# A change to a kernel

A Trainium2 kernel in raw Bass. Each change is traced through the code before it is run; then its result is given, and at the end why.

## The inputs

From the reference program:

~~~python
D_MODEL = 1024
BATCH = 1
SEQ = 512
DEPTH = 1
CHUNK = 64
HEAD_DIM = 64
CONV_GROUPS = 8
CONV_DIM = CONV_GROUPS * HEAD_DIM
RWKV_HEADS = 8
RWKV_DIM = RWKV_HEADS * HEAD_DIM
MIX_DIM = CONV_DIM + RWKV_DIM
CONV_K = 3
DECAY_RANK = 64
ICLR_RANK = 64
GATE_RANK = 160
D_FF = 2816
RWKV_COLS = 3 * RWKV_DIM + DECAY_RANK + ICLR_RANK + GATE_RANK
IN_COLS = 3 * CONV_DIM + RWKV_COLS
RMS_EPS = 1e-6
GN_EPS = HEAD_DIM * 1e-5
DEPTH_2 = 2
Q_BLOCK = 128
EPS = 1e-6
GLA_HEADS = 4
GLA_DK = 64
GLA_DV = 128
GLA_RANK = 16
GLA_TAU = 16.0
DSA_HEADS = 4
DSA_HD = 128
IDX_HEADS = 8
IDX_HD = 64
TOPK_MAX = 256
DIFF_HEADS = 4
DIFF_HD = 64
BR_W = 512
N_BRANCH = 3
N_IN = int(sum(SIZES))
SPLIT_AT = [int(s) for s in np.cumsum(SIZES)[:-1]]
F32 = jnp.float32
_drawn_inputs = setup_inputs
def setup_inputs(seed=0):
    out = dict(first_inputs(seed))
    for name, value in second_inputs(seed + 1).items():
        if name != "x":
            out[name + "_2"] = value
    return out
def setup_inputs(seed=0):
    import zlib
    import numpy as np
    out = dict(_drawn_inputs(seed))
    spreads = {}
    factors = {'w2': 2.688,
     'a0': 2.822,
     'k_k': 5.236,
     'k_a': 4.63,
     'lnx_w': 5.042,
     'lnx_b': 7.663,
     'post_mix_g': 2.888,
     'pre_ffn_g': 2.881,
     'ffn_conv_b': 4.502,
     'post_ffn_g': 4.039,
     'norm_g_2': 3.809,
     'gla_ba_2': 3.949,
     'gla_norm_g_2': 8.0,
     'dsa_qn_g_2': 8.0,
     'dsa_kn_g_2': 8.0,
     'diff_qn_g_2': 8.0,
     'diff_kn_g_2': 8.0,
     'diff_lq1_2': 4.373,
     'diff_lk1_2': 8.0,
     'diff_lq2_2': 3.369,
     'diff_lk2_2': 8.0}
    for name, (base, spread) in spreads.items():
        noise = np.random.default_rng([zlib.crc32(name.encode()), seed]).standard_normal(out[name].shape)
        drawn = base * np.exp(spread * noise) if base else spread * noise
        out[name] = __import__('jax').numpy.asarray(drawn.astype(out[name].dtype))
    for name, factor in factors.items():
        out[name] = (out[name] * factor).astype(out[name].dtype)
    return out
~~~

## The kernel

This version passes the check below. Parts that the changes do not touch are left out, as marked.

~~~python
import concourse.bass as bass
from concourse import mybir
F32 = mybir.dt.float32
F32R = mybir.dt.float32r
ALU = mybir.AluOpType
ACT = mybir.ActivationFunctionType
AX_X = mybir.AxisListType.X
P = 128
T = 512
D = 1024
TT = T // P
KT = D // P
RMS_EPS = 1e-6
BASE = 16544
PW = 256
PANEL = KT * PW
# ... lines 17 to 25 left out
FT = DFF // P
def numbered(sizes):
    at, out = 0, {}
# ... lines 29 to 38 left out
class Panel:
    def __init__(self, name, pieces, kt, tokens, k0):
        self.name = name
        self.k0 = k0
        self.pieces = pieces
# ... lines 44 to 50 stand in the diff
        self.found = {}
        self.moved = {}
class Engine:
    def __init__(self, steps, name, eng, sems):
        self.steps, self.name, self.eng, self.sems = steps, name, eng, sems
        self.done = sems.get(name)
        self.n, self.covered, self.stage = 0, {}, None
    def key(self, step):
        return step if self.stage is None or step[0] in SHARED else (self.stage, step)
    def counted(self, step):
        self.n += 1
        step = self.key(step)
        assert step not in self.steps.found, step
        self.steps.found[step] = (self.name, self.n)
# ... lines 65 to 68 left out
        step = self.key(step)
        assert step not in self.steps.found, step
        self.steps.found[step] = (name, self.steps.moved[name])
    def at(self, step):
        known = self.steps.known
        return known.found[self.key(step)][1] if known else 0
# ... lines 75 to 77 left out
    def point(self, step):
        known = self.steps.known
        return self.sems[known.found[self.key(step)][0] if known else "pe"], self.at(step)
    def so_far(self):
        return self.n if self.steps.known else 0
    def wait_ge(self, sem, value):
        if self.covered.get(sem.name, 0) < value:
            self.covered[sem.name] = value
            self.eng.wait_ge(sem, value)
# ... lines 87 to 91 left out
        at = [start]
        def take(name, shape, dt=F32):
            n = 4
            for s in shape[1:]:
                n *= s
            t = place(name, shape, dt, at[0])
            at[0] += (n + 31) // 32 * 32
            assert at[0] <= nc.sbuf_usable_end // 32 * 32, (name, at[0])
            return t
        return take, at
    take, at = area(BASE)
    m.raw = take("w_raw", [P, 2, PANEL])
    m.wh = take("w_hi", [P, 2, PANEL], F32R)
    m.wl = take("w_lo", [P, 2, PANEL], F32R)
# ... lines 106 to 118 left out
    m.onesP = take("ones", [P, P])
    m.eps = take("eps", [P, 2])
# ... lines 121 to 124 left out
    take, at = area(m.arena)
# ... lines 126 to 146 left out
    m.S = take("state", [P, 2, JT, CK])
# ... lines 148 to 153 left out
    take, at = area(shared)
# ... lines 155 to 168 left out
    take, at = area(m.low_at)
# ... lines 170 to 174 left out
    take, at = area(shared)
# ... lines 176 to 181 left out
    take, at = area(m.low_at)
# ... lines 183 to 187 left out
    take, at = area(m.BK_at)
# ... lines 189 to 192 left out
    take, at = area(m.APR_at)
# ... lines 194 to 199 left out
    take, at = area(m.arena)
# ... lines 201 to 206 left out
    take, at = area(m.arena)
# ... lines 208 to 215 left out
def constants(pool, m):
    q = pool.eng
    def step(ins, name):
        ins.then_inc(pool.done, 1)
        pool.counted(name)
        pool.wait_ge(pool.sems["pool"], pool.at(name))
    step(q.memset(m.prow[:, :], 0.0), "prow zero")
    step(q.memset(m.ident[:, :], 0.0), "ident 0")
    step(q.affine_select(out=m.ident[:, :], in_=m.ident[:, :], compare_op=ALU.not_equal, fill=1.0, base=0,
                         pattern=[[-1, P]], channel_multiplier=1), "ident")
# ... lines 226 to 244 left out
        step(q.affine_select(out=m.smask_w[:, i, :], in_=m.smask_w[:, i, :], compare_op=ALU.is_ge if i else ALU.is_gt,
                        fill=0.0, base=0, pattern=[[1, P]], channel_multiplier=-1), ("table 15", i))
# ... lines 247 to 252 left out
    for v, b in lower:
        step(q.affine_select(out=v, in_=v, compare_op=ALU.is_ge, fill=0.0, base=-b,
                               pattern=[[-2 * b, P // (2 * b)], [0, b]], channel_multiplier=1), ("table 17", b))
    for v, b in lower:
        step(q.affine_select(out=v, in_=v, compare_op=ALU.is_ge, fill=0.0, base=2 * b - 1,
                               pattern=[[2 * b, P // (2 * b)], [0, b]], channel_multiplier=-1), ("table 18", b))
    for d in range(2):
        hv = slice(CK * d, CK * d + CK)
# ... lines 261 to 266 left out
def split_hi(act, m, g, n):
    act.wait_ge(*act.point(("w raw", g)))
    act.wait_ge(act.done, act.so_far())
    if g >= 2:
# ... lines 271 to 276 stand in the diff
    eng.wait_ge(eng.sems["act"], eng.at(("w hi", g)))
    eng.eng.tensor_tensor(m.wl[:, g % 2, c], m.raw[:, g % 2, c], m.wh[:, g % 2, c].bitcast(F32),
                          ALU.subtract).then_inc(eng.done, 1)
    eng.counted(("w lo", g) if half else ("w lo half", g))
def split_lo(eng, m, g, n):
    eng.wait_ge(eng.done, eng.so_far())
    eng.wait_ge(eng.sems["act"], eng.at(("w hi", g)))
    eng.eng.tensor_tensor(m.wl[:, g % 2, 0:n], m.raw[:, g % 2, 0:n], m.wh[:, g % 2, 0:n].bitcast(F32),
                          ALU.subtract).then_inc(eng.done, 1)
    eng.counted(("w lo", g))
# ... lines 287 to 303 left out
def seam_table(act, m, seam):
    act.wait_ge(act.done, act.so_far())
    act.eng.activation(m.stat[:, 1, 0:1], m.eps[:, 0:1], ACT.Sqrt).then_inc(act.done, 1)
    act.counted(seam.key("table"))
def post_sum(act, m, seam, t):
    act.wait_ge(act.sems["pe"], act.at(seam.key("out", t)))
    row_sum(act, m, seam, t, whole(m, t), 0, "post")
def pre_sum(act, m, seam, t):
    act.wait_ge(act.sems["dve"], act.at(seam.key("x", t)))
    row_sum(act, m, seam, t, seam.x[:, t, :], 3, "pre")
def seam_hi(act, m, seam, t):
    for q in range(2):
        act.wait_ge(act.done, act.so_far())
        act.wait_ge(act.sems["pe"], act.at(seam.key("turn", t, q)))
        act.eng.activation(m.hH[:, 4 * q:4 * q + 4, P * t:P * t + P],
                           m.PS[:, seam.bank(t, q), :].rearrange("p (a b) -> p a b", a=4), ACT.Copy).then_inc(act.done, 1)
        act.counted(seam.key("hi", t, q))
def seam_lo(dve, m, seam, t):
    for q in range(2):
        h = slice(4 * q, 4 * q + 4), slice(P * t, P * t + P)
        dve.wait_ge(dve.done, dve.so_far())
        dve.wait_ge(dve.sems["act"], dve.at(seam.key("hi", t, q)))
        dve.eng.tensor_tensor(m.hL[:, h[0], h[1]], m.PS[:, seam.bank(t, q), :].rearrange("p (a b) -> p a b", a=4),
                              m.hH[:, h[0], h[1]].bitcast(F32), ALU.subtract).then_inc(dve.done, 1)
        dve.counted(seam.key("lo", t, q))
def post_add(dve, m, seam, t):
    dve.wait_ge(dve.done, dve.so_far())
    dve.wait_ge(dve.sems["act"], dve.at(seam.key("post sd", t)))
# ... lines 332 to 334 left out
    dve.wait_ge(*dve.point(seam.key("post loaded")))
# ... lines 336 to 341 left out
def half_add(dve, m, seam, t):
    dve.wait_ge(dve.done, dve.so_far())
    dve.wait_ge(dve.sems["pe"], dve.at(seam.key("out", t)))
    dve.eng.tensor_tensor(seam.x[:, t, 2 * PW:D], m.PS[:, t, :], seam.x[:, t, 2 * PW:D], ALU.add).then_inc(dve.done, 1)
    dve.counted(seam.key("x", t))
def pre_norm(dve, m, seam, t):
    dve.wait_ge(dve.done, dve.so_far())
    dve.wait_ge(dve.sems["act"], dve.at(seam.key("pre sd", t)))
# ... lines 350 to 352 left out
    dve.wait_ge(*dve.point(seam.key("pre loaded")))
    if t >= 2:
        dve.wait_ge(dve.sems["pe"], dve.at(seam.key("turn", t - 2, 1)))
# ... lines 356 to 358 left out
def seam_turn(pe, m, banks, seam, t):
    pe.wait_ge(pe.sems["dve"], pe.at(seam.key("xn", t)))
# ... lines 361 to 363 left out
def split_rows(dve, m, rows, step):
# ... lines 365 to 368 left out
    dve.eng.tensor_tensor(m.rnL[:, :], rows, m.rnH[:, :].bitcast(F32), ALU.subtract).then_inc(dve.done, 1)
# ... lines 370 to 373 left out
        last = pe.eng.matmul(out[q, :], m.ind[:, kind, q], x[:, j, :], start=begin, stop=end, skip_group_check=True)
# ... lines 375 to 377 left out
        for step, j, out in outs:
# ... lines 379 to 390 left out
    done, n = {}, 0
    for slot, k in steps.items():
        done[slot] = [(first + i // (2 * KT), i // KT % 2, i % KT) for i in range(n, n + k)]
# ... lines 394 to 405 left out
def turn(pe, m, banks, step, bank, reader, blocks, rows=P, at=0):
    banks.use(bank, reader)
    m.bank[pe.key(step)] = bank
    for i, b in enumerate(blocks):
        n = b.shape[1]
        last = pe.eng.transpose(m.PS[0:n, bank, rows * i:rows * i + rows], b, m.ident[at:at + rows, at:at + rows])
    last.then_inc(pe.done, 1)
    pe.counted(step)
# ... lines 414 to 419 left out
def mixer(m, A, done, sems, seam):
    pe_done, act_done, dve_done, pool_done = (done[n] for n in ("pe", "act", "dve", "pool"))
    PS = m.PS
# ... lines 423 to 435 left out
        sems(n) for n in ("params_loaded", "frows_loaded", "lr_loaded", "g2_loaded", "gain_loaded"))
# ... lines 437 to 460 left out
    def sync(E):
        sp = E.eng
# ... lines 463 to 486 left out
    def tensor(E, banks):
# ... lines 488 to 494 left out
        def turned(step, reader, blocks, rows=P):
# ... lines 496 to 503 left out
        def panel(p, only=None):
            E.wait_ge(*E.point(("w lo", p)))
            H, L = view(m.wh, p), view(m.wl, p)
# ... lines 507 to 539 left out
        panel(4, only=0)
# ... lines 541 to 544 left out
        panel(4, only=1)
# ... lines 546 to 562 left out
        def fill(slot):
            for p, i, k in fill_steps[slot]:
# ... lines 565 to 568 left out
                H, L = view(m.wh, p), view(m.wl, p)
# ... lines 570 to 611 left out
        def half(x, l):
# ... lines 613 to 741 left out
        for before in [("prep", j) for j in range(JT)]:
# ... lines 743 to 795 left out
        def out_part(i, t, ks):
            p, tt = NPROJ + i, slice(P * t, P * t + P)
            H, L = view(m.wh, p), view(m.wl, p)
# ... lines 799 to 1060 left out
    def vector(E):
# ... lines 1062 to 1228 left out
        def tap(p, i, k):
# ... lines 1230 to 1232 left out
            if k == 2:
                ins = dve.tensor_scalar(cv, cu, w, None, ALU.mult)
            else:
                n = 2 - k
                ins = dve.scalar_tensor_tensor(cv[:, n:T], cu[:, 0:T - n], w, cv[:, n:T], ALU.mult, ALU.add)
# ... lines 1238 to 1396 left out
def ffn(m, A, done, sems, seam, after, base):
    pe_done, act_done, dve_done, pool_done = (done[n] for n in ("pe", "act", "dve", "pool"))
    PS = m.PS
# ... lines 1400 to 1402 left out
    DN = FT // 2
    down_base = base + FT
# ... lines 1405 to 1409 left out
    def sync(E):
        sp = E.eng
        up = w_up.rearrange("(k q) n -> q k n", q=P)
        for p in range(FT):
            E.wait_ge(*E.point(("w lo", base + p - 2)))
# ... lines 1415 to 1419 left out
        for kk in range(DN):
            E.wait_ge(*E.point(("w lo", down_base + kk - 2)))
            for i in range(2):
                r = 2 * P * kk + P * i
                sp.dma_start(dn_view(m.raw, kk % 2)[:, i, :], w_down[r:r + P, :]).then_inc(w_loaded[kk % 2], 16)
            E.moved(("w raw", down_base + kk), f"w_loaded{kk % 2}", 2)
            if kk == 8:
                E.wait_ge(dve_done, E.at(("g lo", 5)))
                sp.dma_start(after.post[:, :], A["post_ffn_g"].partition_broadcast(P)).then_inc(gain_loaded, 16)
                E.moved(after.key("post loaded"), "gain_loaded", 1)
                sp.dma_start(after.pre[:, :], A["norm_g_2"][0:1, :].partition_broadcast(P)).then_inc(gain_loaded, 16)
                E.moved(after.key("pre loaded"), "gain_loaded", 1)
    def gpsimd(E):
# ... lines 1433 to 1435 left out
        for kk in range(2):
            g = m.G[:, 2 * kk:2 * kk + 2, :]
            E.wait_ge(dve_done, E.at(("G", 2 * kk + 1)))
            pool.tensor_copy(m.gH[:, kk, :, :], g).then_inc(pool_done, 1)
            E.counted(("g hi", kk))
            E.wait_ge(pool_done, E.at(("g hi", kk)))
            pool.tensor_tensor(m.gL[:, kk, :, :], g, m.gH[:, kk, :, :].bitcast(F32), ALU.subtract).then_inc(pool_done, 1)
            E.counted(("g lo", kk))
    def tensor(E, banks):
        pe = E.eng
        def up(p, i, tt, last):
            H, L = up_view(m.wh, p % 2), up_view(m.wl, p % 2)
# ... lines 1448 to 1450 left out
            ins = project(E, m, (lambda k: H[:, k, c], lambda k: L[:, k, c]),
                          (lambda k: m.hH[:, k, tt], lambda k: m.hL[:, k, tt]), PS[:, b, tt])
            if last:
                ins.then_inc(pe_done, 1)
# ... lines 1455 to 1457 left out
        for half in range(2):
            for q in range(2):
                E.wait_ge(dve_done, E.at(seam.key("lo", 2 * half + q, 1)))
            tt = slice(PW * half, PW * half + PW)
            for p in range(2):
                E.wait_ge(*E.point(("w lo", base + p)))
# ... lines 1464 to 1467 left out
        for p in range(2, FT):
            E.wait_ge(dve_done, E.at(("w lo", base + p)))
            for i in range(2):
                up(p, i, slice(0, T), True)
        def down(kk, t, k):
            H, L = dn_view(m.wh, kk % 2), dn_view(m.wl, kk % 2)
# ... lines 1474 to 1483 left out
        for kk in range(DN - 2):
            E.wait_ge(*E.point(("g lo", kk)))
            E.wait_ge(dve_done, E.at(("w lo", down_base + kk)))
# ... lines 1487 to 1493 left out
        for kk, t in ((A0, 0), (A0, 1), (B0, 0), (B0, 1), (A0, 2), (A0, 3), (B0, 2), (B0, 3)):
            E.wait_ge(dve_done, E.at(("g lo", kk)))
            E.wait_ge(dve_done, E.at(("w lo", down_base + kk)))
# ... lines 1497 to 1506 left out
    def scalar(E):
# ... lines 1508 to 1517 left out
        split_hi(E, m, base + 1, PANEL)
# ... lines 1519 to 1522 left out
        for p in range(FT):
            E.wait_ge(act_done, E.so_far())
            if p >= 2:
                E.wait_ge(dve_done, E.at(("G", p - 2)))
            E.wait_ge(dve_done, E.at(("conv", p, 0)))
            act.activation(m.gel[:, p % 2, :], m.cgu[:, p % 2, 0, :], ACT.Gelu_apprx_tanh).then_inc(act_done, 1)
# ... lines 1529 to 1539 stand in the diff
        post_add(E, m, seam, 0)
        pre_norm(E, m, seam, 0)
        post_add(E, m, seam, 1)
        pre_norm(E, m, seam, 1)
# ... lines 1544 to 1551 left out
        for p in range(FT):
# ... lines 1553 to 1573 left out
            split_lo(E, m, base + p + 2, PANEL)
        for kk in range(2, DN):
            E.wait_ge(dve_done, E.so_far())
            E.wait_ge(act_done, E.at(("g hi", kk)))
# ... lines 1578 to 1584 stand in the diff
           ("gate", 3 * D))
COL, N_IN = numbered(_WIDTHS)
LROW, LROWS = numbered((("norm", KT), ("gla", 1), ("dsa_q", 1), ("dsa_k", 1), ("diff_q", 1), ("diff_k", 1)))
NH = 4
# ... lines 1589 to 1594 stand in the diff
TAKEN, HIDDEN, MASK = -3e38, -1e38, 1e30
def lay_out_layers(nc, m):
    at = [m.arena]
    def take(name, shape, dt=F32, over=None):
        n = 4
        for s in shape[1:]:
            n *= s
        start = at[0] if over is None else over
        t = nc.alloc_sbuf_tensor_at(name, shape, dt, offset=start)
        if over is None:
            at[0] += (n + 31) // 32 * 32
            assert at[0] <= nc.sbuf_usable_end // 32 * 32, (name, at[0])
        return t
    KB = 1024
    mg = at[0]
    m.mg = take("merged", [P, KT, T])
    m.gq = take("gla_q", [P, 2, T], over=mg)
    m.gk = take("gla_k_tokens", [P, TT, 256], over=mg + 4 * KB)
    m.la = take("gla_log_decay", [P, TT, 256], over=mg + 8 * KB)
    m.gt = take("gla_tmp", [P, TT, 256], over=mg + 12 * KB)
    yh = m.low_at
    m.pre3 = take("layer_gain3", [P, D], over=yh)
    m.junk3 = take("layer_squares", [P, D], over=yh + 4 * KB)
    m.xt3 = take("x_tile3", [P, 2, D], over=yh + 8 * KB)
    m.yH = take("y_hi", [P, NH, T], F32R, over=yh)
    m.yL = take("y_lo", [P, NH, T], F32R, over=yh + 8 * KB)
    m.gv = take("gla_v_tokens", [P, TT, BR], over=yh)
    m.St = take("gla_states", [P, 2, CH, P], over=yh + 8 * KB)
    q = at[0]
    m.Q = take("q_feats", [P, NH, T])
    m.K = take("k_feats", [P, NH, T])
# ... lines 1626 to 1632 stand in the diff
    p = at[0]
    m.Px = take("probs", [P, 2, 2, T])
    m.gz = take("gla_z", [P, NH, T], over=p)
    m.relu = take("index_relu", [P, 4, T], over=p)
# ... lines 1637 to 1648 stand in the diff
    m.lam = take("lambda", [P, 8])
    m.lamc = take("lambda_init", [P, 2, 2])
    m.lc = take("lambda_const", [P, 2])
    m.iw = take("index_weights", [P, TT, IH])
    m.dec = take("gla_decay", [P, 2, CH])
    m.top8 = take("top8", [P, 8])
    m.st = take("softmax_stats", [P, 2, 8])
    assert at[0] <= m.fcol_at + 8 * P and end <= m.x_end, (at[0], end)
def layer(m, A, out, done, sems, l, base, seam, after):
    pe_done, act_done, dve_done, pool_done = (done[n] for n in ("pe", "act", "dve", "pool"))
    PS = m.PS
    w_loaded = sems("w_loaded0"), sems("w_loaded1")
    rows_loaded, small_loaded, gain_loaded, stored = (sems(n) for n in ("rows_loaded", "small_loaded", "gain_loaded", "stored"))
    panels = []
    def add(name, pieces, kt=KT, tokens=False, k0=0):
# ... lines 1664 to 1674 left out
    cq, ck, cv, cz = full("cq", 2), full("ck", 2), token_pair("cv", "w_in_2", COL["cv"]), full("cz", 2)
# ... lines 1676 to 1681 left out
    mergeA = merge(0)
    bq, bk, bv, bz = full("bq", 2), full("bk", 2), token_pair("bv", "w_in_2", COL["bv"]), full("bz", 2)
    mergeC = merge(2)
    mergeB = merge(1)
    outs = token_pair("out", "w_out_2", 0) + token_pair("out", "w_out_2", 2 * PW)
# ... lines 1687 to 1692 left out
    def size(p):
        return panels[p].kt * panels[p].w
# ... lines 1695 to 1729 left out
        at = P * sum(range(2, i + 1))
        return m.sc[:, at:at + P * (i + 1)]
    units = [(h, i) for h in range(NH) for i in (3, 2, 1, 0)]
    NU = len(units)
    idx = [(i, h) for i in range(1, TT) for h in range(IH)]
    def sync(E):
        sp = E.eng
        def rows_in():
            rows = [(LROW["norm"], KT, 0, A["norm_g_2"][l:l + 1, :].rearrange("l (a b) -> (l a) b", b=P)),
# ... lines 1739 to 1742 left out
                rows += [(LROW["diff_q"], 1, c, A["diff_qn_g_2"][l:l + 1, :]),
                         (LROW["diff_k"], 1, c, A["diff_kn_g_2"][l:l + 1, :])]
            for r, n, c, src in rows:
                sp.dma_start(m.lrow[r:r + n, c:c + src.shape[1]], src).then_inc(rows_loaded, 16)
# ... lines 1747 to 1754 stand in the diff
            v, at, n = view(m.raw, p), 0, 0
            pieces, kt, k0 = panels[p].pieces, panels[p].kt, panels[p].k0
            ks = kt if len(pieces) > 1 else kt // 2
            for name, c, w in pieces:
                for k in range(0, kt, ks):
# ... lines 1760 to 1763 left out
                    sp.dma_start(v[:, k:k + ks, at:at + w],
                                 s.rearrange("(k q) n -> q k n", q=P)).then_inc(w_loaded[(base + p) % 2], 16)
                    n += 1
                at += w
            E.moved(("w raw", base + p), f"w_loaded{(base + p) % 2}", n)
            if p == 1:
                if l:
                    E.wait_ge(pe_done, E.before(l - 1, ("spv", NU - 1)))
                rows_in()
            if p == NP - 1 and after:
                E.wait_ge(pe_done, E.at(("Lpanel", mergeB + 7, 1)))
                sp.dma_start(after.pre[:, :], A["norm_g_2"][l + 1:l + 2, :].partition_broadcast(P)).then_inc(gain_loaded, 16)
                E.moved(after.key("pre loaded"), "gain_loaded", 1)
        if not after:
            for t in range(TT):
                E.wait_ge(dve_done, E.at(("x", t)))
                sp.dma_start(out[0, P * t:P * t + P, :], m.x[:, t, :]).then_inc(stored, 16)
            sp.wait_ge(stored, 16 * TT)
    def gpsimd(E):
        pool = E.eng
        def step(ins, name):
            ins.then_inc(pool_done, 1)
            E.counted(name)
            E.wait_ge(pool_done, E.at(name))
# ... lines 1788 to 1793 stand in the diff
                step(pool.memset(m.lamc[:, i, 0:1], LAMBDA[i]), ("lambda 0", i))
                step(pool.memset(m.lamc[:, i, 1:2], 1.0 - LAMBDA[i]), ("lambda 1", i))
    def tensor(E, banks):
# ... lines 1797 to 1801 left out
        def panel(p, only=None, half=None):
            a = panels[p]
            E.wait_ge(*E.point(("w lo", base + p)))
            H, W = view(m.wh, p), view(m.wl, p)
            ts = slice(0, T) if half is None else slice(PW * half, PW * half + PW)
# ... lines 1807 to 1830 left out
        def tokens_part(p, t, k):
            a = panels[p]
            H, W = view(m.wh, p), view(m.wl, p)
# ... lines 1834 to 1837 left out
        def token_panel(p, dots=None):
            E.wait_ge(dve_done, E.at(("w lo", base + p)))
# ... lines 1840 to 1849 left out
        def first_out():
            p = outs[0]
            E.wait_ge(dve_done, E.at(("w lo", base + p)))
# ... lines 1853 to 1902 left out
        def values(u, pf):
            h, i = units[u]
            E.wait_ge(act_done, E.at((pf + "pt", u)))
# ... lines 1906 to 1911 left out
        for half in range(2):
            for q in range(2):
                E.wait_ge(dve_done, E.at(seam.key("lo", 2 * half + q, 1)))
            if half:
                panel(lows, half=1)
                panel(iq[0], half=1)
            elif seam.post is None:
                panel(iq[0], only=0, half=0)
                seam_turn(E, m, banks, seam, 2)
                panel(iq[0], only=1, half=0)
                seam_turn(E, m, banks, seam, 3)
                panel(lows, half=0)
            else:
                panel(iq[0], half=0)
                panel(lows, half=0)
                seam_turn(E, m, banks, seam, 2)
                seam_turn(E, m, banks, seam, 3)
# ... lines 1929 to 1935 stand in the diff
            o = start(("z", g), 4 + g, ("la", g))
# ... lines 1937 to 1944 stand in the diff
        panel(gk[0])
        E.wait_ge(act_done, E.at(("Levac", iq[1], 1)))
        index_dots(1, 0)
# ... lines 1948 to 2011 left out
        panel(mergeA, only=0)
# ... lines 2013 to 2041 left out
        panel(mergeC, only=0)
# ... lines 2043 to 2057 left out
        def last_part(p, t):
            E.wait_ge(dve_done, E.at(("w lo", base + p)))
# ... lines 2060 to 2074 left out
    def scalar(E):
        act = E.eng
        def high(p):
            if p < NP:
                split_hi(E, m, base + p, size(p))
        def evac(p, i):
# ... lines 2081 to 2083 left out
            E.wait_ge(act_done, E.so_far())
            E.wait_ge(pe_done, E.at(("Lpanel", p, i)))
            if p == lows:
                act.activation(m.ikf[0:64, :], PS[0:64, b, :], ACT.Copy).then_inc(act_done, 1)
# ... lines 2088 to 2094 stand in the diff
            else:
                dst, scale, fn = featdst[p, i]
                ins = act.activation(dst, PS[0:tiles(p)[i], b, :], fn, scale=scale)
            ins.then_inc(act_done, 1)
            E.counted(("Levac", p, i))
        def relus(i):
            vis = P * (i + 1)
            for h in range(IH):
# ... lines 2103 to 2110 left out
        def square(tag, n, src, *need):
            E.wait_ge(act_done, E.so_far())
            for before in need:
                E.wait_ge(*E.point(before))
# ... lines 2115 to 2122 left out
        def exps(u, pf, comps, scale):
# ... lines 2124 to 2127 left out
            if u > 1:
                E.wait_ge(act_done, E.so_far())
                E.wait_ge(pe_done, E.at((pf + "pt mm", u - 2)))
            for c in comps:
# ... lines 2132 to 2137 left out
                ins = act.activation(dst, src, ACT.Exp, bias=m.st[:, u % 2, 2 + c:3 + c], scale=scale,
                                     accum_out=m.st[:, u % 2, 4 + c:5 + c])
                ins.then_inc(act_done, 1)
# ... lines 2141 to 2143 left out
        def probs_t(u, pf):
            vis = P * (units[u][1] + 1)
            E.wait_ge(act_done, E.so_far())
            E.wait_ge(pe_done, E.at((pf + "pt mm", u)))
# ... lines 2148 to 2150 left out
            act.activation(m.PT[:, u % 2, 0:vis], PS[:, 6, 0:vis], ACT.Copy).then_inc(act_done, 1)
            E.counted((pf + "pt", u))
        def head_out(u, pf):
# ... lines 2154 to 2156 left out
            act.activation(m.O[:, h, P * i:P * i + P], PS[:, 7, 0:P], ACT.Copy).then_inc(act_done, 1)
            E.counted((pf + "out", u))
        def gate(p, i):
            E.wait_ge(act_done, E.so_far())
            E.wait_ge(pe_done, E.at(("Lpanel", p, i)))
            base = max(b for b in (mergeA, mergeB, mergeC) if b <= p)
            r = (p - base) // 2
            if r >= 2:
                E.wait_ge(act_done, E.so_far())
                E.wait_ge(dve_done, E.at(("gated", base, 2 * (r - 2) + i)))
            act.activation(m.sq3[:, 2 * (r % 2) + i, :], PS[:, bank(p, i), :], ACT.Tanh,
                           scale=0.5).then_inc(act_done, 1)
            E.counted(("Levac", p, i))
        def branch_hi(tag, ready):
            for h in range(NH):
                E.wait_ge(act_done, E.so_far())
                E.wait_ge(dve_done, E.at((ready, h)))
                act.activation(m.yH[:, h, :], m.O[:, h, :], ACT.Copy).then_inc(act_done, 1)
                E.counted((tag, h))
        def token_evac(p):
            for t in order(p):
                E.wait_ge(act_done, E.so_far())
                E.wait_ge(pe_done, E.at(("Lpanel", p, t)))
                act.activation(tokdst[p][:, t, :], PS[:, bank(p, t), :], ACT.Copy).then_inc(act_done, 1)
                E.counted(("Levac", p, t))
        def step(p):
            if p in wide:
                if p not in pairs:
                    token_evac(p)
                high(p + 2)
                return
            evac(p, 0)
            high(p + 2)
            evac(p, 1)
# ... lines 2191 to 2220 left out
        act.activation(m.lam[:, 2:4], m.lam[:, 0:2], ACT.Exp).then_inc(act_done, 1)
# ... lines 2222 to 2229 left out
        act.activation(m.gt[:, :, :], m.gt[:, :, :], ACT.Exp, scale=-1.0).then_inc(act_done, 1)
        E.counted("z exp")
        E.wait_ge(act_done, E.so_far())
        act.activation(m.gt[:, :, :], m.gt[:, :, :], ACT.Ln, bias=m.eps[:, 1:2], scale=1.0).then_inc(act_done, 1)
# ... lines 2234 to 2241 left out
        for g in range(2):
# ... lines 2243 to 2245 left out
            act.activation(m.gt[:, 2 * g:2 * g + 2, :], PS[:, 4 + g, :].rearrange("p (a b) -> p a b", a=2),
                           ACT.Exp, scale=1.0 / TAU).then_inc(act_done, 1)
# ... lines 2248 to 2259 left out
        for h in range(NH):
            E.wait_ge(act_done, E.so_far())
            E.wait_ge(pe_done, E.at(("o", h)))
            act.activation(m.O[:, h, :], PS[:, 4 + h, :], ACT.Copy, scale=lname("gla")).then_inc(act_done, 1)
# ... lines 2264 to 2274 left out
        E.wait_ge(act_done, E.so_far())
        E.wait_ge(dve_done, E.at("gla spread done"))
        root("diff sd", "diff ss", 7, 1.0 / 64)
        branch_hi("gla hi", "gla y")
# ... lines 2279 to 2284 stand in the diff
        for u in range(NU):
            probs_t(u, "d")
            if u % 2:
                high(mergeA + u // 2 + 2)
            if u + 2 < NU:
                exps(u + 2, "d", (0, 1), 64 ** -0.5)
            if u + 1 < NU:
                p, i = mergeA + (u + 1) // 2, (u + 1) % 2
                if panels[p].name == "gate":
                    gate(p, i)
            head_out(u, "d")
        for h in range(NH):
            square("dout sq", h, m.O[:, h, :], ("dout", NU - 1), "diff ss", ("gated", mergeA, 7))
        step(bq[0])
        step(bq[1])
# ... lines 2300 to 2316 left out
        gate(mergeC, 0)
        for u in range(NU):
# ... lines 2319 to 2321 left out
            if u + 2 < NU:
                exps(u + 2, "s", (0,), P ** -0.5)
            if u + 1 < NU:
                p, i = mergeC + (u + 1) // 2, (u + 1) % 2
                if panels[p].name == "gate":
                    gate(p, i)
            head_out(u, "s")
# ... lines 2329 to 2345 stand in the diff
            seam_table(E, m, after)
    def vector(E):
        dve = E.eng
        def low(p):
            if p < NP:
                split_lo(E, m, base + p, size(p))
        def evac(p, i):
            if p in by_dve:
                E.wait_ge(dve_done, E.so_far())
                E.wait_ge(pe_done, E.at(("Lpanel", p, i)))
                if p == bq[0] and i == 0:
                    E.wait_ge(dve_done, E.so_far())
                    E.wait_ge(pe_done, E.at(("dlogits", NU - 1)))
                dve.tensor_copy(featdst[p, i][0], PS[:, bank(p, i), :]).then_inc(dve_done, 1)
                E.counted(("Levac", p, i))
        def step(p):
            evac(p, 0)
            low(p + 2)
            evac(p, 1)
        def scores(i):
            vis = P * (i + 1)
            for h in range(IH):
# ... lines 2368 to 2371 left out
                if h == 0:
                    ins = dve.tensor_scalar(s, r, w, None, ALU.mult)
                else:
                    ins = dve.scalar_tensor_tensor(s, r, w, s, ALU.mult, ALU.add)
                ins.then_inc(dve_done, 1)
# ... lines 2377 to 2390 left out
        def bias(i):
            s = score(i)
            E.wait_ge(dve_done, E.so_far())
            dve.tensor_scalar(s, s, TAKEN, 1.0, ALU.is_equal, ALU.subtract).then_inc(dve_done, 1)
# ... lines 2395 to 2411 left out
        def softmax_max(u, pf):
            h, i = units[u]
            vis, st = P * (i + 1), m.st[:, u % 2, :]
# ... lines 2415 to 2426 left out
            if pf == "d":
                ins = dve.tensor_reduce(st[:, 0:2], PS[:, logit_bank(u, 0):logit_bank(u, 0) + 2, 0:vis], AX_X,
                                        ALU.max)
            elif i == 0:
                ins = dve.tensor_reduce(st[:, 0:1], PS[:, 4 + u % 2, 0:vis], AX_X, ALU.max)
            else:
# ... lines 2433 to 2435 left out
                ins = dve.tensor_tensor_reduce(m.Px[:, u % 2, 0, 0:vis], PS[:, 4 + u % 2, 0:vis], score(i),
                                               1.0, -3e38, ALU.add, ALU.max, st[:, 0:1])
            ins.then_inc(dve_done, 1)
# ... lines 2439 to 2442 left out
            dve.tensor_scalar(st[:, 2:2 + n], st[:, 0:n], -scale, None, ALU.mult).then_inc(dve_done, 1)
            E.counted((pf + "max", u))
        def softmax_norm(u, pf):
            vis, st = P * (units[u][1] + 1), m.st[:, u % 2, :]
            n = 2 if pf == "d" else 1
            E.wait_ge(dve_done, E.so_far())
            E.wait_ge(act_done, E.at((pf + "exp", u, n - 1)))
            dve.reciprocal(st[:, 6:6 + n], st[:, 4:4 + n]).then_inc(dve_done, 1)
# ... lines 2451 to 2453 left out
            if pf == "d":
                dve.tensor_scalar(p1, p1, st[:, 7:8], m.lam[:, 5:6], ALU.mult, ALU.mult).then_inc(dve_done, 1)
                E.counted(("weighed", u))
                E.wait_ge(dve_done, E.so_far())
                dve.scalar_tensor_tensor(p0, p0, st[:, 6:7], p1, ALU.mult, ALU.add).then_inc(dve_done, 1)
            else:
                dve.tensor_scalar(p1, p1, st[:, 6:7], None, ALU.mult).then_inc(dve_done, 1)
            E.counted((pf + "normed", u))
        def gated(p, i):
            base = max(b for b in (mergeA, mergeB, mergeC) if b <= p)
# ... lines 2464 to 2471 left out
            if base == mergeA:
                ins = dve.tensor_scalar(g, s, 0.5, None, ALU.mult)
            else:
                ins = dve.scalar_tensor_tensor(g, s, 0.5, g, ALU.mult, ALU.add)
# ... lines 2476 to 2511 left out
        E.wait_ge(pe_done, E.at("turn lrow"))
        dve.tensor_copy(m.lcol[:, 0:LROWS], PS[:, 7, 0:LROWS]).then_inc(dve_done, 1)
        E.counted("lcol")
        E.wait_ge(*E.point("small"))
# ... lines 2516 to 2521 left out
        E.wait_ge(pool_done, E.before(0, ("lambda 1", 1)))
# ... lines 2523 to 2527 left out
        E.wait_ge(pe_done, E.at("turn iw"))
        dve.tensor_scalar(m.iw[:, :, :],
                          PS[:, 6, 0:TT * (RANK + IH)].rearrange("p (t n) -> p t n", t=TT)[:, :, RANK:],
                          64 ** -0.5 * IH ** -0.5, None, ALU.mult).then_inc(dve_done, 1)
# ... lines 2532 to 2534 left out
        dve.tensor_tensor(m.lam[:, 4:5], m.lam[:, 3:4], m.lam[:, 2:3], ALU.subtract).then_inc(dve_done, 1)
        E.counted("lambda diff")
        E.wait_ge(dve_done, E.so_far())
        dve.tensor_tensor(m.lam[:, 5:6], m.lam[:, 4:5], m.lc[:, 0:1], ALU.subtract).then_inc(dve_done, 1)
# ... lines 2539 to 2541 left out
        for g in range(2):
            dve.scalar_tensor_tensor(m.la[:, 2 * g:2 * g + 2, :], PS[:, 4 + g, :].rearrange("p (a b) -> p a b", a=2),
                                     0.0, m.gt[:, 2 * g:2 * g + 2, :], ALU.min, ALU.subtract).then_inc(dve_done, 1)
# ... lines 2545 to 2563 left out
        for c in range(CH):
            for f in range(2):
# ... lines 2566 to 2568 left out
                if c == 0:
                    ins = dve.tensor_copy(m.St[:, f, 0, :], u)
                else:
                    ins = dve.scalar_tensor_tensor(m.St[:, f, c, :], m.St[:, f, c - 1, :], m.dec[:, f, c:c + 1], u,
                                                   ALU.mult, ALU.add)
                ins.then_inc(dve_done, 1)
# ... lines 2575 to 2597 left out
        low(cv[0])
# ... lines 2599 to 2604 left out
        branch_lo("gla lo", "gla hi")
        for n in range(4):
            normed("diff n", "diff spread", n)
        low(cz[0] + 1)
        top(17, 19)
# ... lines 2610 to 2617 stand in the diff
        for u in range(1, NU):
# ... lines 2619 to 2631 stand in the diff
        rows("dout rn", "dout sd")
        top(38, 41)
        evac(bk[0], 0)
        evac(bk[0], 1)
# ... lines 2636 to 2645 left out
        low(bv[0])
# ... lines 2647 to 2654 left out
        low(bz[1])
# ... lines 2656 to 2660 left out
        low(mergeC)
        step(bz[1])
        softmax_max(0, "s")
        softmax_norm(0, "s")
        softmax_max(1, "s")
        softmax_norm(1, "s")
        for u in range(1, NU):
# ... lines 2668 to 2678 stand in the diff
            E.wait_ge(act_done, E.at(("sout", 4 * h + 3)))
            dve.tensor_tensor(o, o, m.Z[:, h, :], ALU.mult).then_inc(dve_done, 1)
            E.counted(("dsa y", h))
        branch_lo("dsa lo", "dsa hi")
        def merged_lo(j):
            E.wait_ge(dve_done, E.so_far())
            E.wait_ge(act_done, E.at(("merged hi", j)))
            dve.tensor_tensor(m.hL[:, j, :], m.mg[:, j, :], m.hH[:, j, :].bitcast(F32),
                              ALU.subtract).then_inc(dve_done, 1)
            E.counted(("merged lo", j))
        for p in range(mergeB, mergeB + 6):
            if panels[p].name == "br":
# ... lines 2691 to 2702 stand in the diff
        for t in order(outs[1]):
            E.wait_ge(dve_done, E.so_far())
            E.wait_ge(pe_done, E.at(("Lpanel", outs[1], t)))
            x = m.x[:, t, 0:2 * PW]
            dve.tensor_tensor(x, PS[:, bank(outs[1], t), :], x, ALU.add).then_inc(dve_done, 1)
            E.counted(("Levac", outs[1], t))
        for t in range(0 if after else TT):
            E.wait_ge(dve_done, E.so_far())
            E.wait_ge(pe_done, E.at(("Lpanel", outs[3], t)))
# ... lines 2712 to 2715 left out
def program(nc, A, out, steps):
    m = lay_out(nc, A)
    lay_out_layers(nc, m)
    m.PS = nc.alloc_psum_tensor("psum", [P, 8, T], F32)
    m.bank = {}
    made = {}
    def sems(name):
# ... lines 2723 to 2730 left out
    parts = [(None, mixer(m, A, made, sems, to_ffn)), (None, ffn(m, A, made, sems, to_ffn, to_first, 18)),
             (0, layer(m, A, out, made, sems, 0, 51, to_first, to_second)),
             (1, layer(m, A, out, made, sems, 1, 104, to_second, None))]
# ... lines 2734 to 2771 left out
        arrays, A = {}, {}
# ... lines 2773 to 2784 left out
~~~

## The check

Each version is built for the chip and then run in the instruction-level simulator with its race detector on. The run must end, and the outputs must be finite and agree with the reference within bounds. A version can fail by a data race, a semaphore race, a deadlock, NaN or inf, wrong values, a read of memory that it has not written, or a refusal by the build. The simulator fills memory that was never written with NaN and refuses most reads of bytes that still belong to an earlier tile.

## Change 1, to the kernel above

~~~diff
--- before.py
+++ after.py
@@ -44,7 +44,7 @@
         self.kt = kt
         self.tokens = tokens
         self.w = sum(c[2] for c in pieces)
-SHARED = ("seam", "w raw", "w hi", "w lo", "w used")
+SHARED = ("seam", "w raw", "w hi half", "w hi", "w lo half", "w lo", "w used")
 class Steps:
     def __init__(self, known=None):
         self.known = known
@@ -271,6 +271,23 @@
         act.wait_ge(act.sems["pe"], act.at(("w used", g - 2)))
     act.eng.activation(m.wh[:, g % 2, 0:n], m.raw[:, g % 2, 0:n], ACT.Copy).then_inc(act.done, 1)
     act.counted(("w hi", g))
+def split_hi_halves(act, m, g, n):
+    act.wait_ge(*act.point(("w raw", g)))
+    if g >= 2:
+        act.wait_ge(act.sems["pe"], act.at(("w used", g - 2)))
+    for half in range(2):
+        c = slice(n // 2 * half, n // 2 * (half + 1))
+        act.wait_ge(act.done, act.so_far())
+        act.eng.activation(m.wh[:, g % 2, c], m.raw[:, g % 2, c], ACT.Copy).then_inc(act.done, 1)
+        act.counted(("w hi", g) if half else ("w hi half", g))
+def split_lo_halves(dve, m, g, n):
+    for half in range(2):
+        c = slice(n // 2 * half, n // 2 * (half + 1))
+        dve.wait_ge(dve.done, dve.so_far())
+        dve.wait_ge(dve.sems["act"], dve.at(("w hi", g) if half else ("w hi half", g)))
+        dve.eng.tensor_tensor(m.wl[:, g % 2, c], m.raw[:, g % 2, c], m.wh[:, g % 2, c].bitcast(F32),
+                              ALU.subtract).then_inc(dve.done, 1)
+        dve.counted(("w lo", g) if half else ("w lo half", g))
 def split_lo_half(eng, m, g, n, half):
     c = slice(n // 2 * half, n // 2 * (half + 1))
     eng.wait_ge(eng.done, eng.so_far())
@@ -1529,11 +1546,14 @@
             E.counted(("gelu", p))
             split_hi(E, m, base + p + 2, PANEL)
         for kk in range(2, DN):
-            split_hi(E, m, down_base + kk, PANEL)
+            if kk < DN - 1:
+                split_hi(E, m, down_base + kk, PANEL)
             E.wait_ge(act_done, E.so_far())
             E.wait_ge(dve_done, E.at(("G", 2 * kk + 1)))
+            E.wait_ge(pe_done, E.at(("dn mm", kk - 2)))
             act.activation(m.gH[:, kk % 2, :, :], m.G[:, 2 * kk:2 * kk + 2, :], ACT.Copy).then_inc(act_done, 1)
             E.counted(("g hi", kk))
+        split_hi_halves(E, m, down_base + DN - 1, PANEL)
         seam_table(E, m, after)
     def vector(E):
         dve = E.eng
@@ -1578,7 +1598,9 @@
             dve.tensor_tensor(m.gL[:, kk % 2, :, :], m.G[:, 2 * kk:2 * kk + 2, :], m.gH[:, kk % 2, :, :].bitcast(F32),
                               ALU.subtract).then_inc(dve_done, 1)
             E.counted(("g lo", kk))
-            split_lo(E, m, down_base + kk, PANEL)
+            if kk < DN - 1:
+                split_lo(E, m, down_base + kk, PANEL)
+        split_lo_halves(E, m, down_base + DN - 1, PANEL)
     return sync, gpsimd, tensor, scalar, vector
 _WIDTHS = (("gq", 256), ("gk", 256), ("gv", 512), ("ga", 16), ("gz", 512), ("bq", 512), ("bk", 512), ("bv", 512),
            ("iq", 512), ("ik", 64), ("iw", 8), ("bz", 512), ("cq", 512), ("ck", 512), ("cv", 512), ("cz", 512),
@@ -1589,6 +1611,7 @@
 IH = 8
 CH = T // 64
 RANK = 16
+LOWS = RANK + IH
 TAU = 16.0
 TOP = 128
 LAMBDA = tuple(0.8 - 0.6 * 2.718281828459045 ** (-0.3 * l) for l in range(2))
@@ -1626,7 +1649,6 @@
     m.V = take("v_toks", [P, TT, BR])
     m.Z = take("z_feats", [P, NH, T])
     m.ikf = take("ik_feats", [P, T], over=q + 8 * KB)
-    m.lw = take("lowrank_iw", [RANK + IH, T], over=q + 24 * KB)
     o = at[0]
     m.O = take("branch_out", [P, NH, T])
     m.sq3 = take("squares3", [P, NH, T])
@@ -1637,12 +1659,12 @@
     pt = at[0]
     m.PT = take("probs_t", [P, 2, T])
     m.rn3 = take("norm_rows3", [P, T], over=pt)
-    m.wa2 = take("gla_wa2", [RANK, 256], over=pt)
-    m.ba = take("gla_ba", [1, 256], over=pt + KB)
     m.lam_in = take("lambda_in", [P, 4, 64], over=pt + 2 * KB)
     m.lamt = take("lambda_tmp", [P, 2, 64], over=pt + 3 * KB)
     m.lrow = take("layer_rows", [LROWS, P], over=pt + 7 * KB // 2)
     m.sc = take("index_scores", [P, P * sum(range(2, TT + 1))])
+    m.lw = take("lowrank_iw", [LOWS + LOWS // 3, T])
+    m.wa2 = take("gla_wa2", [LOWS + LOWS // 3, 256])
     m.later = m.bd
     at[0], end = m.fcol_at, at[0]
     m.lcol = take("layer_cols", [P, 16])
@@ -1747,8 +1769,10 @@
             E.moved("rows", "rows_loaded", len(rows))
             for i, n in enumerate(("diff_lq1_2", "diff_lk1_2", "diff_lq2_2", "diff_lk2_2")):
                 sp.dma_start(m.lam_in[:, i, :], A[n][l:l + 1, :].partition_broadcast(P)).then_inc(small_loaded, 16)
-            sp.dma_start(m.wa2[:, :], A["gla_wa2_2"][l, :, :]).then_inc(small_loaded, 16)
-            sp.dma_start(m.ba[:, :], A["gla_ba_2"][l:l + 1, :]).then_inc(small_loaded, 16)
+            if l == 0:
+                E.wait_ge(pool_done, E.at("low ones"))
+            sp.dma_start(m.wa2[0:RANK, :], A["gla_wa2_2"][l, :, :]).then_inc(small_loaded, 16)
+            sp.dma_start(m.wa2[LOWS:LOWS + 1, :], A["gla_ba_2"][l:l + 1, :]).then_inc(small_loaded, 16)
             E.moved("small", "small_loaded", 6)
         for p in range(NP):
             E.wait_ge(*E.point(("w lo", base + p - 2)))
@@ -1788,6 +1812,8 @@
         if l == 0:
             E.wait_ge(pe_done, E.before(None, ("y mean", JT - 1)))
             E.wait_ge(dve_done, E.before(None, ("conv", FT - 1, 1)))
+            step(pool.memset(m.wa2[:, :], 0.0), "low zeros")
+            step(pool.memset(m.lw[:, :], 1.0), "low ones")
             step(pool.affine_select(out=m.later[:, :], in_=m.later[:, :], compare_op=ALU.is_gt, fill=0.0, base=0,
                                     pattern=[[-1, P]], channel_multiplier=1), "later 3")
             for i in range(2):
@@ -1929,7 +1955,7 @@
         E.wait_ge(*E.point("rows"))
         turn(E, m, banks, "turn lrow", 7, "lcol", [m.lrow[:, :]], rows=LROWS)
         E.wait_ge(act_done, E.at(("Levac", lows, 0)))
-        turn(E, m, banks, "turn iw", 6, "iw", [m.lw[:, P * t:P * t + P] for t in range(TT)],
+        turn(E, m, banks, "turn iw", 6, "iw", [m.lw[0:LOWS, P * t:P * t + P] for t in range(TT)],
              rows=RANK + IH)
         E.wait_ge(*E.point("small"))
         for g in range(2):
@@ -1937,8 +1963,7 @@
             for q in range(2):
                 t = 2 * g + q
                 oo = o[:, 256 * q:256 * q + 256]
-                pe.matmul(oo, m.lw[0:RANK, P * t:P * t + P], m.wa2[:, :], start=True, stop=False)
-                last = pe.matmul(oo, m.onesP[0:1, :], m.ba[:, :], start=False, stop=True)
+                last = pe.matmul(oo, m.lw[:, P * t:P * t + P], m.wa2[:, :], start=True, stop=True)
             last.then_inc(pe_done, 1)
             E.counted(("z", g))
         panel(iq[1])
@@ -2088,7 +2113,9 @@
                 E.counted("ik low")
                 act.activation(m.ikf[64:P, :], PS[0:64, b, :], ACT.Copy).then_inc(act_done, 1)
                 E.counted("ik high")
-                ins = act.activation(m.lw[:, :], PS[64:64 + RANK + IH, b, :], ACT.Copy)
+                if l == 0:
+                    E.wait_ge(pool_done, E.at("low ones"))
+                ins = act.activation(m.lw[0:LOWS, :], PS[64:64 + LOWS, b, :], ACT.Copy)
             elif panels[p].tokens:
                 ins = act.activation(tokdst[p][:, 2 * i:2 * i + 2, :],
                                      PS[:, b, :].rearrange("p (a b) -> p a b", a=2), ACT.Copy)
@@ -2279,6 +2306,9 @@
         step(cv[1])
         step(cz[0])
         step(cz[1])
+        E.wait_ge(act_done, E.so_far())
+        act.activation(m.st[:, 0, 2:4], m.eps[:, :], ACT.Exp).then_inc(act_done, 1)
+        E.counted("exp table")
         exps(0, "d", (0, 1), 64 ** -0.5)
         exps(1, "d", (0, 1), 64 ** -0.5)
         gate(mergeA, 0)
@@ -2329,17 +2359,24 @@
         E.wait_ge(act_done, E.so_far())
         E.wait_ge(pe_done, E.at(("Lpanel", mergeC + 7, 1)))
         branch_hi("dsa hi", "dsa y")
-        for p in range(mergeB, mergeB + 7):
+        for p in range(mergeB, mergeB + 6):
             if panels[p].name == "gate":
                 gate(p, 0)
                 gate(p, 1)
             high(p + 2)
-        for j in range(KT):
+        def merged_hi(j):
             E.wait_ge(act_done, E.so_far())
             E.wait_ge(dve_done, E.at(("gated", mergeB, j)))
             act.activation(m.hH[:, j, :], m.mg[:, j, :], ACT.Copy).then_inc(act_done, 1)
             E.counted(("merged hi", j))
+        gate(mergeB + 6, 0)
+        gate(mergeB + 6, 1)
+        split_hi_halves(E, m, base + outs[0], size(outs[0]))
+        for j in range(KT - 2):
+            merged_hi(j)
         high(outs[1])
+        merged_hi(KT - 2)
+        merged_hi(KT - 1)
         high(outs[2])
         high(outs[3])
         if after:
@@ -2610,8 +2647,9 @@
         for n in range(4, 8):
             normed("diff n", "diff spread", n)
         low(mergeA)
-        step(cz[1])
+        E.wait_ge(act_done, E.at("exp table"))
         softmax_max(0, "d")
+        low(mergeA + 1)
         softmax_norm(0, "d")
         softmax_max(1, "d")
         softmax_norm(1, "d")
@@ -2619,13 +2657,14 @@
             p, i = mergeA + u // 2, u % 2
             if u + 1 < NU:
                 softmax_max(u + 1, "d")
+            if i == 0:
+                low(p + 1)
             top(18 + u, 19 + u)
             if u + 1 < NU:
                 softmax_norm(u + 1, "d")
             if panels[p].name == "br":
                 gated(p, i)
-            if i:
-                low(p + 2)
+        low(bq[1])
         step(bq[0])
         top(34, 38)
         step(bq[1])
@@ -2668,11 +2707,13 @@
             p, i = mergeC + u // 2, u % 2
             if u + 1 < NU:
                 softmax_max(u + 1, "s")
+            if i == 0:
+                low(p + 1)
+            if u + 1 < NU:
                 softmax_norm(u + 1, "s")
             if panels[p].name == "br":
                 gated(p, i)
-            if i:
-                low(p + 2)
+        low(mergeB + 1)
         for h in range(NH):
             o = m.O[:, h, :]
             E.wait_ge(dve_done, E.so_far())
@@ -2691,12 +2732,13 @@
                 gated(p, 0)
                 gated(p, 1)
             low(p + 2)
-        low(outs[0])
+        split_lo_halves(E, m, base + outs[0], size(outs[0]))
         for j in range(KT - 2):
             merged_lo(j)
         for i in range(2):
             gated(mergeB + 7, i)
-            merged_lo(KT - 2 + i)
+        merged_lo(KT - 2)
+        merged_lo(KT - 1)
         low(outs[1])
         low(outs[2])
         low(outs[3])
~~~

### Trace

1. Hunks in order.
 - `SHARED` gains "w hi half" and "w lo half".
 - New `split_hi_halves` and `split_lo_halves` on `wh`, `wl`, `raw`, slot g%2.
 - ffn scalar: panel DN-1 split after the loop in halves; new wait on ("dn mm", kk-2) before `gH[kk%2]`.
 - ffn vector: the matching halves.
 - `LOWS` = 24. `lw` becomes [32, 512] and `wa2` [32, 256], each with its own space after `sc`; `ba` goes.
 - sync: `wa2` rows 0:16 and row 24 loaded, layer 0 behind "low ones".
 - gpsimd: two memsets.
 - tensor: the "z" matmul has K=32, one per tile; "turn iw" reads rows 0:24.
 - scalar: `lw[0:24]` written, a wait in layer 0; an "exp table" activation into `st[:,0,2:4]`; the end of mergeB reordered.
 - vector: `step(cz[1])` removed, lows moved in both softmax loops, end of mergeB reordered.

2. `SHARED`. `key` returns the bare tuple for a shared first item. The halves count ("w hi half", g) and ("w hi", g), and the same for lo. The new g are 50 (down_base 40 + 10), 51+outs[0] and 104+outs[0]. Could a key be counted twice and trip `assert step not in self.steps.found`? The ordinary `split_hi` for 50 is skipped by `if kk < DN - 1`, and the ordinary high/low of outs[0] are gone. Callers of `split_lo_half` are left out. A string step such as "exp table" has a single character as step[0], so it is not shared.

3. Halves, g=50, n=2048. ACT waits for raw 50 and for "w used" 48, writes [0:1024], waits for itself, writes [1024:2048], counting "w hi half" then "w hi". DVE takes the low of each half after the matching hi. May DVE overwrite `wl` while the PE still reads panel 48? ACT's first half follows "w used" 48 and DVE waits for that half, so the order carries over. Sync reloads the raw slot on "w lo", which is the second half, and its `so_far` wait covers the first. The Trainium skill states that same-engine order alone does not protect dependent Vector operations; `so_far` waits stand before each half.

4. ffn order. kk=2: split_hi(42), then g hi(2) after G 5 and dn mm 0. kk=9: split_hi(49), dn mm 7. kk=10: no split, g hi(10) after dn mm 8, then the halves of 50. Formerly the `gH[0]` reuse at kk=10 was covered by the "w used" 48 wait inside split_hi; the new wait on dn mm 8 replaces it. The count of "dn mm" lies in the left-out PE lines, so its existence cannot be read here. DVE at kk=10: g lo(10) needs g hi(10), which now precedes the halves on ACT; then the lo halves. PE does kk=8 in its first loop (range(9)) from g lo 8 and w lo 48, so dn mm 8 needs nothing later. Raw 50 waits for w lo 48. No cycle.

5. `lw` and `wa2` contents. "low zeros" fills all 32 rows of `wa2`; the DMAs then write rows 0:16 and row 24. "low ones" fills `lw`; ACT overwrites rows 0:24. Products: rows 0-15 low rank times wa2, rows 16-23 index weights times 0, row 24 one times ba, rows 25-31 one times 0. That equals the former pair of matmuls. 32 partitions from 0, both fp32, output 256 columns: legal. One `start=True, stop=True` matmul per 256 columns: a second start in the bank clears only written bits, per the Trainium skill's PSUM page, and nothing accumulates onto the first afterwards.

6. Who writes before the reads? Pool steps wait for themselves; "low ones" follows "low zeros". Sync waits "low ones" before the `wa2` DMAs; PE waits "small", whose count stays 4+2 = 6. ACT waits "low ones" before `lw[0:24]`; PE waits Levac of lows. In layer 1 no memset runs; rows 24-31 of `lw` and the zeros of `wa2` must survive. Both now have their own `take` space, and the printed overlays sit at earlier addresses. The layer 1 DMA waits for spv NU-1 of layer 0, long after its "z" reads.

7. Does the memset hit live mixer or ffn bytes? Pool waits y mean and conv(FT-1,1). DVE's last conv follows the whole mixer. Ffn's `G`, `gH` and `gL` are still live then; their addresses (lines 201 to 215) are left out. `lw` follows merged 16 KiB, five 8 KiB feature buffers (Q, K, V, Z, O), `sq3` 8, `Px` 8, `PT` 4 and `sc` 4.5, roughly 80 KiB above the arena, while `G` at 22×2 KiB is 44 KiB and `gH`, `gL` are 8 KiB each. Overlap looks unlikely but is not excluded. Growth is 2048+1024 bytes; the limit m.x_end is left out, so no sum can be formed.

8. "exp table". ACT writes `st[:,0,2:4]` from `eps` [P,2]; shapes agree. DVE now waits for "exp table" before `softmax_max(0,"d")` writes `st[:,0,0:2]` and then 2:4, and exps read those. Write after write is ordered. Could the wait hang? ACT reaches it after step(cz[1]), which needs PE panel cz[1], whose low is `low(cz[0] + 1)`, earlier on DVE. No cycle.

9. Removed `step(cz[1])` on DVE. It held evac(cz[1]) and low(mergeA+1). The low reappears after softmax_max(0). Is an evacuation lost? The evac runs only for p in `by_dve`, which is left out. DVE handles cz[0] only by lows, and ACT runs step(cz[1]); its evac carries scale and function, which DVE's tensor_copy would ignore. It points to ACT owning cz.

10. Loop "d". Old: odd u gave low(p+2), mergeA+2 to mergeA+9. New: u=2 gives mergeA+2, u=4 mergeA+3, u=14 mergeA+8, then low(bq[1]) = mergeA+9. Each once. At u=2 DVE waits for high(mergeA+2), ACT's u=1 after probs_t(1), needing normed 1, done before the loop. At u=4, high(mergeA+3) follows probs_t(3), and normed 3 was at DVE u=2. At u=14, high(mergeA+8) is at ACT u=13, normed 13 at DVE u=12. exps(u+1) comes after that high on ACT and softmax_norm(u+1) comes after the low on DVE, so the orders agree. Panel mergeA+2 is due only around unit 4 by ACT's pairing, while DVE's preceding max is of unit 3; the PE sequence itself is left out.

11. Loop "s". Same pattern: u=2 mergeC+2, u=14 mergeC+8 = mergeB, then low(mergeB+1). low(mergeC+1) remains in step(bz[1]). ACT's highs in lines 2319 to 2321 are left out but unchanged.

12. mergeB end. ACT: p=mergeB..+5 with high up to mergeB+7, gate(mergeB+6), halves of outs[0] = mergeB+8, merged_hi 0-5, high(outs[1]), merged_hi 6, 7. DVE: lows to mergeB+7, halves of outs[0], merged_lo 0-5, gated(mergeB+7,0/1), merged_lo 6, 7, low(outs[1]). Does high(outs[1]) block gated 6? It waits for PE use of mergeB+7, which gated(mergeB+7,·) also needs; gated itself does not wait for merged_hi 6. `hH` overwriting still follows gate(mergeB+6,1), which waits for the last gate panel. Counts hold and no cycle appears.

13. Weighing. No printed line yields a fault. Open remain "dn mm", the left-out PE order and the placement of 3 KiB. The riskiest new access is the Pool memset of `lw`, then ACT's write to it, closed by `E.wait_ge(pool_done, E.at("low ones"))`. The forecast is a pass.

Verdict before the run: it passes the check (chance of passing: 79 in 100).

### Result

The version passed the check. It also gave the right result on a Trainium2 chip.

## Why change 1 passed

A near version failed with a data race:

~~~text
RaceCondition: Single-core race (core 0)
WRITE(lowrank_iw_162) without proper synchronization with prior op WRITE(lowrank_iw_162) which is Pool instruction #73, but this WRITE is only synchronized with Pool instructions through #71.
Prior Instruction I-842 :  PL Memset wait:S[pool_done]>=67 out=[dt.float32@lowrank_iw_162_set:[[512, 32], [1, 512]]] mode=Const constant=1065353216  update:S[pool_done]++1
Current Instruction I-12669 : ACT Activation out=[dt.float32@lowrank_iw_162_set:[[512, 24], [1, 512]]] in=[dt.float32@psum_set+263168:[[4096, 24], [1, 512]], 0, 1, 0] func=ActivationFunctionType.Copy  update:S[act_done]++1
~~~

From that version to this one:

~~~diff
--- before.py
+++ after.py
@@ -2114,4 +2114,6 @@
                 act.activation(m.ikf[64:P, :], PS[0:64, b, :], ACT.Copy).then_inc(act_done, 1)
                 E.counted("ik high")
+                if l == 0:
+                    E.wait_ge(pool_done, E.at("low ones"))
                 ins = act.activation(m.lw[0:LOWS, :], PS[64:64 + LOWS, b, :], ACT.Copy)
             elif panels[p].tokens:
~~~

The easiest place to break is `lw`. The change moves it to its own space, fills all 32 rows once with `step(pool.memset(m.lw[:, :], 1.0), "low ones")`, and then lets ACT overwrite rows 0 to 23 with `ins = act.activation(m.lw[0:LOWS, :], ...)`. Pool and ACT run independently, so only a semaphore orders the two writes. The added `if l == 0:` with `E.wait_ge(pool_done, E.at("low ones"))` supplies it, and layer 1 repeats no memset.

The near version lacks exactly those two lines. Its message names Pool's memset I-842, 32 rows of 512, constant 1065353216 (fp32 1.0), as instruction #73, against ACT's I-12669, 24 rows of 512, ordered with Pool only through #71. The PE's later wait for "small" cannot help: the DMAs behind it wait for "low ones", but that orders the "z" reads, not ACT's write nor the "turn iw" read that stands before that wait. A late memset could put ones over the low-rank rows; that outcome was not run.

The deciding rule, that writes by two engines to the same bytes need a semaphore, comes from the message; the Trainium skill's architecture page also calls unsynced concurrent access a real hazard.

The trace in hindsight. The forecast was right. Step 6 decided it: "ACT waits "low ones" before `lw[0:24]`", and step 13 named that line as the riskiest access; the near version's race confirms the choice. 

Recounted and holding: panel 50, 32 rows, six small loads, low(mergeA+2) to low(mergeA+8) plus `low(bq[1])`.

Steps resting on left-out lines or a guess: 2 (the callers of `split_lo_half`), 4 (the "dn mm" count), 6 (overlays placed at `m.low_at`, whose address is not printed), 7 (addresses and space), 9 (which engine owns cz), 10 (PE order), 11 (ACT's highs) and 12 ("gated itself does not wait for merged_hi 6"). The pass settles the doubts on "dn mm", space, evacuation and deadlock; the right chip result agrees.

To carry over. When a change prefills a buffer on one engine and another engine then overwrites part of it, check that the second writer waits for the fill, or for something that itself follows the fill; a wait on the later reader's path does not order the two writes.
